# A change to a kernel

A Trainium2 kernel in raw Bass. Each change is traced through the code before it is run; then its result is given, and at the end why.

## The inputs

From the reference program:

~~~python
D_MODEL = 1024
BATCH = 1
SEQ = 1024
DEPTH = 1
DEC_BATCH = 8
DEC_SEQ = 4
PAST_LEN = 8192
PAGE_SIZE = 128
D_MIX = D_MODEL
D_CONV = D_MIX // 2
D_LRU = D_MIX - D_CONV
CONV_GROUPS = 8
LRU_HEADS = 8
LRU_HEAD_DIM = D_LRU // LRU_HEADS
CONV_WIDTH = 31
LRU_CONV_WIDTH = 4
LRU_C = 8.0
D_FF = 2816
D_PLE = 256
D_IN = 2 * D_CONV + 2 * D_LRU
EPS = 1e-6
FFN_RES_WEIGHT = 0.5
kernel_name = "hymba_conformer_rglru_macaron_step"
~~~

The reference program's inputs, by name, type and shape:

~~~text
x_prompt: float32 [1, 1024, 1024]
x_sample: float32 [8, 4, 1024]
cache_conv: float32 [1, 8, 30, 512]
state_lru_conv: float32 [1, 8, 3, 512]
state_lru_h: float32 [1, 8, 512]
p_prompt: float32 [1, 1, 1024, 256]
p_sample: float32 [1, 8, 4, 256]
ffn1_pre_g: float32 [1, 1024]
ffn1_post_g: float32 [1, 1024]
ffn1_w_gu: float32 [1, 1024, 5632]
ffn1_w_down: float32 [1, 2816, 1024]
mix_pre_g: float32 [1, 1024]
mix_post_g: float32 [1, 1024]
w_in: float32 [1, 1024, 2048]
conv_w: float32 [1, 31, 512]
conv_b: float32 [1, 512]
conv_norm_g: float32 [1, 512]
lru_conv_w: float32 [1, 4, 512]
lru_conv_b: float32 [1, 512]
lru_wa: float32 [1, 8, 64, 64]
lru_ba: float32 [1, 512]
lru_wx: float32 [1, 8, 64, 64]
lru_bx: float32 [1, 512]
lru_lambda: float32 [1, 512]
w_out: float32 [1, 1024, 1024]
ffn2_pre_g: float32 [1, 1024]
ffn2_post_g: float32 [1, 1024]
ffn2_w_gu: float32 [1, 1024, 5632]
ffn2_w_down: float32 [1, 2816, 1024]
ple_norm_g: float32 [1, 1024]
ple_w_gate: float32 [1, 1024, 1024]
ple_w_proj: float32 [1, 256, 1024]
ple_post_g: float32 [1, 1024]
~~~

## The kernel

This version passes the check below. Parts that the changes do not touch are left out, as marked.

~~~python
from contextlib import ExitStack
import concourse.bass as bass
from concourse import mybir
F32 = mybir.dt.float32
F32R = mybir.dt.float32r
ALU = mybir.AluOpType
ACT = mybir.ActivationFunctionType
P = 128
D = 1024
KT = D // P
FF = 2816
NJ = 4
# ... lines 13 to 20 left out
CH, LH = CW - 1, LW - 1
# ... lines 22 to 30 left out
G = 2
NI = FF // P // G
WIDE = 256
HALF = KT * WIDE // 2
# ... lines 35 to 38 left out
VECTORS = [("ffn1_pre_g", 8), ("ffn1_post_g", 8), ("mix_pre_g", 8), ("mix_post_g", 8),
# ... lines 40 to 45 left out
NROWS = sum(n for _, n in VECTORS)
# ... lines 47 to 50 left out
def ring_plan():
# ... lines 52 to 63 left out
    put("params")
# ... lines 65 to 126 left out
TILES = [t for _, _, t in NORMS]
# ... lines 128 to 130 left out
def square_order():
    out = []
    for i, t in enumerate(TILES):
# ... lines 134 to 136 left out
        elif i != SEAM_POST:
# ... lines 138 to 182 left out
RING, RING_N = ring_plan()
# ... lines 184 to 186 left out
def gate_at(f, i, c):
    if isinstance(i, int) and i == 0 and c == NC - 1:
        return RING["ffn", f] + (4 + KT) * c
    return RING["ffn", f] + 4 * c
def down_at(f, i, c):
    if isinstance(i, int) and i == 0 and f == 1 and c < NC - 1:
# ... lines 193 to 196 left out
def gate_tile(f, i, c, t):
    if isinstance(i, int) and (f, i) == (0, 0):
        return RING["first", c, t]
    if isinstance(i, int) and (f, i, c) == (1, 0, 2):
        return RING["ffn", f] + 4 * 2 + KT + EARLY + t
    if isinstance(i, int) and i == NI - 1:
        return RING["ffn", f] + ((0, 1, 2, 3), (4, 13, 14, 15), (16, 25, 26, 27))[c][t]
    return gate_at(f, i, c) + t
def down_tile(f, i, c, m):
    if isinstance(i, int) and (f, i, c) == (1, 0, 1) and m >= EARLY:
        return RING["ffn", f] + 4 * 3 + KT + m
    if isinstance(i, int) and i == NI - 1:
# ... lines 209 to 212 left out
def build(nc, a, out):
    ctx = ExitStack()
    with ctx:
# ... lines 216 to 234 left out
        w_hi = [tile(f"w_hi{s}", [P, KT * WIDE], F32R) for s in range(2)]
        wl_at = [at[0], at[0] + 4 * KT * WIDE]
        w_lo = [tile(f"w_lo{s}", [P, KT * WIDE], F32R) for s in range(2)]
        raw = tile("raw", [P, KT * WIDE])
# ... lines 239 to 243 left out
        ident_r = tile("ident", [P, P], F32R)
        ident = ident_r[:, :].bitcast(F32)
        ones = tile("ones", [P, 2])
        params = tile("params", [P, 3 * P])
# ... lines 248 to 257 left out
        rawd, rawd_at, _ = place("rawd", [P, G * D])
# ... lines 259 to 265 left out
        rows = place("rows", [P, 3 * P], offset=wd_at)[0]
# ... lines 267 to 318 left out
        ps_aux = ctx.enter_context(nc.psum_tensor("ps_aux", [P, 2, 512], F32))
# ... lines 320 to 335 left out
        def y_piece(c, h):
# ... lines 337 to 342 left out
            return raw[:, 512 * (h - 3):512 * (h - 3) + 512]
# ... lines 344 to 348 left out
        def vec(name, k):
            return params[:, ROW[name] + k:ROW[name] + k + 1]
# ... lines 351 to 356 left out
        def st_in(j, r0, r1):
            return params[:, 2 * P + 32 * j + r0:2 * P + 32 * j + r1]
        def sem(name):
            return ctx.enter_context(nc.semaphore(name))
# ... lines 361 to 364 left out
        psum_free = sem("psum_free")
        aux_full = sem("aux_full")
        aux_free = sem("aux_free")
        raw_in = [sem(f"raw_in{h}") for h in range(2)]
        wide_hi = sem("wide_hi")
        wide_lo = sem("wide_lo")
# ... lines 371 to 404 left out
        gw_hi_done = sem("gw_hi_done")
        gw_lo_done = sem("gw_lo_done")
        xc_done = sem("xc_done")
        xc_hi_done = sem("xc_hi_done")
        xc_lo_done = sem("xc_lo_done")
        lru_act = sem("lru_act")
        lru_gain = sem("lru_gain")
        lru_sqrt = sem("lru_sqrt")
        scan_done = sem("scan_done")
        gelu_done = sem("gelu_done")
        yb_done = sem("yb_done")
        yb_hi_done = sem("yb_hi_done")
        yb_lo_done = sem("yb_lo_done")
        cn_done = sem("cn_done")
        cn_silu = sem("cn_silu")
        yc_lo_done = sem("yc_lo_done")
        conv_out = [sem(f"conv_out{j}") for j in range(NJ)]
        states_out = sem("states_out")
        p_read = sem("p_read")
        pt_hi = sem("pt_hi")
        gate_sig = sem("gate_sig")
# ... lines 426 to 431 stand in the diff
        gu_src = [a[f"ffn{f}_w_gu"][0].rearrange("(k p) (s i n) -> s i p k n", p=P, s=2, n=WIDE)
                  for f in (1, 2)]
        down_src = [a[f"ffn{f}_w_down"][0].rearrange("(i t p) n -> i p t n", t=G, p=P)
                    for f in (1, 2)]
        win_src = a["w_in"][0].rearrange("(k p) (u n) -> u p k n", p=P, n=WIDE)
        wout_src = a["w_out"][0].rearrange("(k p) (u n) -> u p k n", p=P, n=WIDE)
        pg_src = a["ple_w_gate"][0].rearrange("(k p) (u n) -> u p k n", p=P, n=WIDE)
        IN_UNITS = [0, 2, 1, 3, 4, 5, 6, 7]
        def wide_src(v):
            if v < WIDE0["mix"]:
                return gu_src[0][v % 2, v // 2]
            if v < WIDE0["mix"] + 8:
                return win_src[IN_UNITS[v - WIDE0["mix"]]]
            if v < WIDE0["ffn2"]:
                return wout_src[(v - WIDE0["mix"]) % 4]
            if v < WIDE0["ple"]:
                v -= WIDE0["ffn2"]
                return gu_src[1][v % 2, v // 2]
            return pg_src[(v - WIDE0["ple"]) % 4]
        def wide_gain(v):
            if v < WIDE0["mix"]:
# ... lines 453 to 484 left out
        def load_rows(eng, half):
            for name, n in VECTORS[8 * half:8 * half + 8]:
                src = a[name] if name != "lru_conv_w" else a[name][0]
                eng.dma_start(rows[ROW[name]:ROW[name] + n, 0:P],
                              src.rearrange("a (k p) -> (a k) p", p=P)).then_inc(rows_in, 16)
            if half == 0:
                return
            eng.dma_start(rows[0:CW * NJ, P:2 * P],
                          a["conv_w"][0].rearrange("a (k p) -> (a k) p", p=P)).then_inc(rows_in, 16)
            eng.dma_start(st_rows[0:NB * LH, :],
                          a["state_lru_conv"][0].rearrange("b w n -> (b w) n")).then_inc(rows_in, 16)
            eng.dma_start(st_rows[NB * LH:NB * LH + NB, :], a["state_lru_h"][0]).then_inc(rows_in, 16)
        FIRST = NORM["conv", 0]
        GATED = 2 * FIRST
        LAST_GATED = AUX["i", 11] + 1 - GATED
        def aux_gated(n):
            return n - GATED + 1
        def inverse(i):
            b = 4 * (POS[i] % 2)
            return std[:, b:b + 3]
# ... lines 505 to 520 stand in the diff
                v0, d0 = WIDE0[f"ffn{f + 1}"], NI * f
                load_down(d0, down_src[f][0])
                load_wide(v0 + 2)
                load_wide(v0 + 3)
                with eng.Fori(1, NI - 1) as i:
                    load_down(i + d0, down_src[f][i])
                    load_wide(i * 2 + (v0 + 2), gu_src[f][0, i + 1])
                    load_wide(i * 2 + (v0 + 3), gu_src[f][1, i + 1])
                load_down(d0 + NI - 1, down_src[f][NI - 1])
                load_wide(v0 + 2 * NI)
                if f == 0:
                    load_wide(v0 + 2 * NI + 1)
            def store(c, h):
                q, half = h % 3, h // 3
                lo, r0, to = C * c + P * q - tokens(c, h), C * c + P * q, slice(512 * half, 512 * half + 512)
                n = P - lo
                if c == 2 and h > 2:
                    eng.wait_ge(last_rows, h - 2)
                else:
                    eng.wait_ge(psum_free, RING["y", c, h] + 1)
                if c == 2 and q == 2:
                    n = LAST - 2 * P
                    eng.dma_start(out["y_sample"].rearrange("b t n -> (b t) n")[:, to],
                                  y_piece(c, h)[lo + n:P, :]).then_inc(y_out[c], 16)
                eng.dma_start(out["y_prompt"][0, r0:r0 + n, to], y_piece(c, h)[lo:lo + n, :]
# ... lines 546 to 554 stand in the diff
                    eng.wait_ge(taps_out, 16 * 2 * NJ)
                    eng.wait_ge(toep_zero, t + 1)
                else:
                    eng.wait_ge(aux_full, AUX["conv", t - 2] + 1)
                j, s = divmod(t, CSLOT)
                for q in range(4):
                    src = toep_dram[P * j + BLK * q + CG * s:P * j + BLK * q + CG * s + CG
                                    ].rearrange("c h p n -> p (c h) n")
                    eng.dma_start(toep(t)[BLK * q:BLK * q + BLK, :, :, BLK * q:BLK * q + BLK
                                          ].rearrange("p cc b n -> p (cc b) n"), src
                                  ).then_inc(toep_in[t % 2], 16)
            load_wide(WIDE0["mix"] + 2)
            eng.wait_ge(gate_zero, 1)
            for g, name in enumerate(("lru_wa", "lru_wx")):
                w = a[name][0].rearrange("(j two) r n -> two r j n", two=2)
                for half in range(2):
                    eng.dma_start(gate_raw[64 * half:64 * half + 64, g, :, 64 * half:64 * half + 64],
                                  w[half]).then_inc(gate_in, 16)
            load_toep(0)
            load_wide(WIDE0["mix"] + 3)
            load_toep(1)
            load_wide(WIDE0["mix"] + 4)
            for t in range(2, 6):
                load_toep(t)
            load_wide(WIDE0["mix"] + 5)
            for t in range(6, 10):
                load_toep(t)
            load_wide(WIDE0["mix"] + 6)
            for t in range(10, 4 * CSLOT):
                load_toep(t)
            for v in range(WIDE0["mix"] + 7, WIDE0["mix"] + 11):
                load_wide(v)
# ... lines 587 to 591 left out
            for v in range(WIDE0["mix"] + 11, WIDE0["ffn2"] + 2):
                load_wide(v)
# ... lines 594 to 609 left out
            load_wide(WIDE0["ple"] + 1)
            for v in range(WIDE0["ple"] + 2, N_WIDE):
                load_wide(v)
# ... lines 613 to 621 left out
        def _(eng):
            eng.memset(ident[:, :], 0.0).then_inc(const_ready, 1)
# ... lines 624 to 628 left out
            eng.affine_select(out=ident_r[:, :], in_=ident[:, :], compare_op=ALU.not_equal, fill=1.0,
# ... lines 630 to 692 left out
        def _(eng):
# ... lines 694 to 703 left out
            def wide(s, k, t):
                sl = slice(k * WIDE + t * P, k * WIDE + t * P + P)
                return w_hi[s][:, sl], w_lo[s][:, sl]
            def tile_product(dst, s, t, c, mid=None, xs=(x_hi, x_lo), halves=None):
                for k in range(KT):
                    if halves is not None and k % 4 == 0:
                        eng.wait_ge(wide_lo, halves + k // 4 + 1)
# ... lines 711 to 717 left out
            def start_products(c, ts, mid=None):
                dsts = [bank(RING["first", c, t]) for t in ts]
                for k in range(KT):
                    if c == 0 and k % 4 == 0 and ts[0] != 3:
                        eng.wait_ge(wide_lo, ts[0] + k // 4 + 1)
# ... lines 723 to 731 left out
            def norm_sum(name, c):
# ... lines 733 to 737 left out
                elif i > 0:
# ... lines 739 to 741 left out
                scale = ones[:, 0:1] if TILES[i] == KT else ones[:, 1:2]
                for q in range(3):
                    t0 = min(P * q, C - P)
                    mm = eng.matmul(ps_aux[:, n % 2, q:q + 1], ssum[:, i % 2, t0:t0 + P],
                                    scale, start=True, stop=True)
                mm.then_inc(aux_full, 1)
            def norm_spread(name, c):
# ... lines 749 to 753 left out
                elif i > 0:
                    eng.wait_ge(spread_out, POS[i])
                for q in range(3):
                    t0 = min(P * q, C - P)
                    mm = eng.transpose(ps_aux[:, n % 2, t0:t0 + P],
                                       inverse(i)[:, q:q + 1].broadcast_to([P, P]), ident[:, :])
                mm.then_inc(aux_full, 1)
            def down_products(f, i, c, ms=range(KT), mid=None):
                Q = NI * NC * G * f
                eng.wait_ge(a_lo_done, i * (NC * G) + (Q + 2 * c + 2))
                for m in ms:
# ... lines 765 to 767 left out
                    for t in range(G):
                        sl = slice(t * D + m * P, t * D + m * P + P)
                        mm = passes(dst, wd_hi[:, sl], wd_lo[:, sl], a_hi(c, t),
# ... lines 771 to 774 left out
            def last_downs(f, mid):
                i, c = NI - 1, NC - 1
                done = i * (NC * G) + NI * NC * G * f + 2 * c
                def half(m, t):
# ... lines 779 to 781 left out
                    sl = slice(t * D + m * P, t * D + m * P + P)
                    mm = passes(ps[:, off % BANKS, 0:C], wd_hi[:, sl], wd_lo[:, sl],
# ... lines 784 to 796 left out
            def gate_products(f, i, c, mid=None, ts=range(4)):
                for t in ts:
                    s, h = SPECS[t]
                    by_half = isinstance(i, int) and (f, i) == (1, 0) and c == 0 and h == 0
# ... lines 801 to 806 left out
            def wide_ready(f, i, s):
                eng.wait_ge(wide_lo, i * 4 + (2 * WIDE0[f"ffn{f + 1}"] + 2 * (s + 1)))
# ... lines 809 to 839 left out
                        norm_sum(post, 1)
                    if m == 6:
                        norm_spread(post, 1)
                gate_products(f, i, 0)
                gate_products(f, i, 1, ts=(0,))
                down_ready(f, i)
                down_products(f, i, 0)
                gate_products(f, i, 1, in_gates, (1, 2, 3))
                gate_products(f, i, 2, ts=(0,))
                down_products(f, i, 1)
                gate_products(f, i, 2, in_gates, (1, 2, 3))
                last_downs(f, in_downs)
            def to_features(src, n, c, k):
                dst = bank(n)
                for q in range(3):
                    w = min(P, C - P * q)
                    mm = eng.transpose(dst[:, P * q:P * q + w],
                                       src(3 * c + q)[0:w, k * P:k * P + P], ident[0:w, 0:w])
                mm.then_inc(psum_full, 1)
            def features(c, ks):
                if c < NC:
# ... lines 861 to 871 stand in the diff
                mm = eng.transpose(dst[:, 2 * P + 32 * j:2 * P + 32 * j + 32],
# ... lines 873 to 883 stand in the diff
                        features(c + 1, (4 + k // 4,))
                def fourth(k):
                    if k in (2, 5):
                        features(c + 1, (6 + k // 4,))
                start_products(c, (0, 1), first_sums)
                features(c + 1, range(4))
                start_products(c, (2,), third)
                start_products(c, (3,), fourth)
            down_ready(0, 0)
            for c in range(NC):
                down_products(0, 0, c)
            with eng.Fori(1, NI - 1) as i:
                ffn_step(0, i)
            ffn_last(0, "post1", "pre2")
            def vg_group(c, ns, mid=None):
                dsts = [bank(RING["vg", c, n]) for n in ns]
                for k in range(KT):
                    if k % 2 == 0:
                        eng.wait_ge(x_lo_done, PAIRS * c + k // 2 + 1)
                    for dst, n in zip(dsts, ns):
                        wh, wl = wide(n // 2, k, n % 2)
# ... lines 905 to 915 left out
            def vg_part(c, ns, q):
                eng.wait_ge(x_lo_done, PAIRS * c + q + 1)
                for n in ns:
# ... lines 919 to 926 left out
                    elif (q, n) == (1, 1):
# ... lines 928 to 942 left out
            def lru_gates(x):
                j, c, t = lru_tile(x)
                for g, which in enumerate("ri"):
                    n = AUX[which, x]
                    eng.wait_ge(aux_free, aux_gated(n - 2))
                    passes(ps_aux[:, n % 2, 0:C], gw_hi[:, g, j, :], gw_lo[:, g, j, :],
# ... lines 949 to 958 left out
            def conv_begin(t):
# ... lines 960 to 963 left out
                elif t == 1:
# ... lines 965 to 971 left out
            def conv_part(t, ccs):
                j, s = divmod(t, CSLOT)
                n = AUX["conv", t]
                for cc in ccs:
                    if cc == 0:
                        conv_begin(t)
                    dst = ps_aux[:, n % 2, cc * NOUT:cc * NOUT + NOUT]
# ... lines 979 to 996 left out
            def pair_part(p, t, k):
# ... lines 998 to 1005 left out
                elif slot is not None:
                    conv_part(slot, (k,))
            for p in range(6):
                u, c = 4 + p // NC, p % NC
                if c == 0:
                    eng.wait_ge(wide_lo, 2 * (WIDE0["mix"] + u + 1))
# ... lines 1012 to 1035 left out
            for j in range(NJ):
                mm = eng.transpose(ps[0:36, n % BANKS, j * P:j * P + P], st_out[:, j, :], ident[:, :])
# ... lines 1038 to 1099 left out
            def ple_proj(c, n):
                q = n % 4
                for t in range(2):
                    dst = bank(RING["ple", c, q, 2 + t])
                    for k in range(PT):
                        sl = slice(k * D + (2 * q + t) * P, k * D + (2 * q + t) * P + P)
                        mm = passes(dst, wd_hi[:, sl], wd_lo[:, sl], a_hi(c, k),
# ... lines 1107 to 1111 left out
            def to_tokens(c, hs):
                for h in hs:
                    t0, dst = tokens(c, h), bank(RING["y", c, h], 512)
                    for k in range(4):
# ... lines 1116 to 1120 left out
                        mm = eng.transpose(dst[:, k * P:k * P + P], acc[:, kk, t0:t0 + P], ident[:, :])
                    mm.then_inc(psum_full, 1)
            def x_to_tokens(c, hs):
                for h in hs:
                    t0, dst = tokens(c, h), bank(RING["x", c, h], 512)
                    for k in range(4):
                        kk, to = 4 * (h // 3) + k, slice(k * P, k * P + P)
                        eng.matmul(dst[:, to], x_hi[:, kk, t0:t0 + P], ident_r[:, :], start=True,
                                   stop=False)
                        mm = eng.matmul(dst[:, to], x_lo[:, kk, t0:t0 + P], ident_r[:, :],
# ... lines 1131 to 1165 left out
            to_tokens(1, range(6))
            ple_gates(*PLE_SEQ[11], ts=(0,))
            to_tokens(0, range(3))
            ple_gates(*PLE_SEQ[11], ts=(1,))
            ple_proj(*PLE_SEQ[11])
            to_tokens(0, range(3, 6))
            norm_sum("post4", 2)
            to_tokens(2, range(3))
            x_to_tokens(2, range(3, 6))
            to_tokens(2, range(3, 6))
        @block.scalar
        def _(eng):
            own = [0]
            def done(ins):
                own[0] += 1
                ins.then_inc(act_own, 1)
                eng.wait_ge(act_own, own[0])
            def split_half(v, h, s=None, gain=None, last_use=None, waited=False):
                if s is None:
                    s, gain = v % 2, wide_gain(v)
                if last_use is None and v >= 2 and not waited:
                    last_use = wide_last_use(v - 2)
# ... lines 1188 to 1200 stand in the diff
                    split_half(v, h)
            def split_down(d, last_use=None):
                if last_use is not None:
                    eng.wait_ge(psum_full, last_use)
                eng.wait_ge(rawd_in, d * 16 + 16)
                eng.activation(wd_hi[:, :], rawd[:, :], ACT.Copy).then_inc(down_hi, 1)
            def square(i, m, src, src_sem=None, count=None, offset=0.0):
                if src_sem is not None:
                    eng.wait_ge(src_sem, count)
                if m == 0:
                    if i > 1:
                        eng.wait_ge(aux_full, AUX["norm", i - 2] + 1)
                    dst = ssum[:, i % 2, :]
                else:
                    n = ADD_AT[i, m]
                    if n >= SQ:
                        eng.wait_ge(add_done, n - SQ + 1)
                    dst = sq[:, n % SQ, :]
                eng.activation(dst, src, ACT.Square, bias=offset).then_inc(sq_done, 1)
            def mean(name, c):
# ... lines 1221 to 1225 left out
                eng.activation(std[:, 8:11], ps_aux[:, n % 2, 0:3], ACT.Identity, bias=eps_t[:, :]
                               ).then_inc(mean_done, 1)
            def spread(name, c):
# ... lines 1229 to 1231 left out
                eng.activation(rstd_tile(i), ps_aux[:, n % 2, 0:C], ACT.Copy).then_inc(spread_out, 1)
# ... lines 1233 to 1236 left out
            def pair_hi(c, x0, src, q):
                eng.wait_ge(x_new, x0 + PAIRS * c + q + 1)
                eng.activation(x_hi[:, 2 * q:2 * q + 2, cols(c)], src(c, 2 * q, 2), ACT.Copy
# ... lines 1240 to 1244 left out
            def silu(f, i, c, h):
# ... lines 1246 to 1248 left out
                if f or not isinstance(i, int) or i or c:
                    eng.wait_ge(prod_done, q - 1)
                eng.activation(tmp_s[:, h, :], tmp_g[:, h, :], ACT.Silu).then_inc(silu_done, 1)
            def hidden_hi(f, i, c, h):
                R, Q = RING["ffn", f], NI * NC * G * f
                eng.wait_ge(prod_done, NC * G * i + (Q + 2 * c + h + 1))
                if not isinstance(i, int) or i:
                    eng.wait_ge(psum_full, STEP * i + (R - STEP + 4 * NC + KT * (c + 1)))
                eng.activation(a_hi(c, h), tmp_a[:, h, :], ACT.Copy).then_inc(a_hi_done, 1)
            def hidden_chunk(f, i, c, next_half, hook=None):
# ... lines 1259 to 1264 left out
                last = isinstance(i, int) and (i == NI - 1 or f == 1)
# ... lines 1266 to 1275 left out
            def halves(f, i):
                def next_half(s, h):
                    V = WIDE0[f"ffn{f + 1}"]
                    if isinstance(i, int) and i == NI - 1:
                        split_half(V + 2 * NI + s, h)
                    else:
                        split_half(i * 2 + (V + 2 + s), h, s, f"ffn{f + 1}_pre_g",
                                   i * STEP + (gate_tile(f, i, 2, 1 + 2 * s) + 1))
                return next_half
            def down_hi_part(f, i):
                split_down(i + NI * f, None if isinstance(i, int) and i == 0
# ... lines 1287 to 1327 left out
                mean(pre, 0)
                post_square(f, post, 1, 3)
                post_square(f, post, 1, 4)
                hidden_hi(f, i, 2, 1)
                for m in range(5, KT):
                    post_square(f, post, 1, m)
                half(0, 1)
                spread(pre, 0)
                mean(post, 1)
                spread(post, 1)
                half(1, 0)
                pair(1, 0)
                half(1, 1)
            def feature(c, ks):
                for k in ks:
                    n = RING["xT", c, k]
                    eng.wait_ge(psum_full, n + 1)
                    eng.activation(x_hi[:, k, cols(c)], ps[:, n % BANKS, 0:C], ACT.Copy)
                    square(NORM["pre1", c], k, ps[:, n % BANKS, 0:C])
            load_x(eng, 0)
            load_rows(eng, 0)
# ... lines 1349 to 1363 stand in the diff
                    hidden_chunk(0, 0, c, None,
                                 lambda at: at == "u0" and feature(c + 1, range(4, KT)))
                else:
                    hidden_chunk(0, 0, c, halves(0, 0), lambda at: at == "g0" and down_hi_part(0, 0))
            eng.wait_ge(half_done, 1)
            eng.activation(sp[:, 1, :], sp[:, 0, :], ACT.Exp).then_inc(sp_act, 1)
            for h in range(2):
                halves(0, 0)(1, h)
            eng.wait_ge(rev_done, 2)
            for j in range(NJ):
                for half in range(2):
                    first = rev[:, j, 2 * BLK * half + BLK - 1:2 * BLK * half + BLK]
                    rows_of = bass.AP(tensor=first.tensor, offset=first.offset,
                                      ap=[first.ap[0], [-1, BLK], [1, BLK]])
                    eng.dma_start(toep_dram[P * j:P * j + P, half, :, :], rows_of
                                  ).then_inc(taps_out, 16)
            with eng.Fori(1, NI - 1) as i:
                ffn_step(0, i)
            ffn_last(0, "post1", "pre2", 0)
            def p_features(c):
                for k in range(PT):
                    n = RING["pT", c, k]
                    eng.wait_ge(psum_full, n + 1)
                    eng.activation(a_hi(c, k), ps[:, n % BANKS, 0:C], ACT.Copy
# ... lines 1388 to 1414 left out
            split_half(WIDE0["mix"] + 2, 0, waited=True)
# ... lines 1416 to 1421 left out
            split_half(WIDE0["mix"] + 2, 1, waited=True)
# ... lines 1423 to 1426 left out
            eng.activation(gw_hi[:, :, :, :], gate_raw[:, :, :, :], ACT.Copy).then_inc(gw_hi_done, 1)
            split_wide(WIDE0["mix"] + 3)
            def conv_evict(t):
# ... lines 1430 to 1434 left out
                src = ps_aux[:, n % 2, 0:CG * NOUT].rearrange("p (cc m) -> p m cc", cc=CG)
                eng.activation(zt[:, 0:SEQ // BLK, CG * s:CG * s + CG], src[:, 2 * NB:NOUT, :],
                               ACT.Copy)
                eng.activation(zt[:, SEQ // BLK:, CG * s:CG * s + CG], src[:, 0:2 * NB:2, :],
                               ACT.Copy).then_inc(aux_free, 1)
# ... lines 1440 to 1447 left out
            def lru_high(p):
                eng.wait_ge(xc_done, 2 * p + 2)
                eng.activation(xc_hi[:, :, :], xc[:, :, :], ACT.Copy).then_inc(xc_hi_done, 1)
            def lru_gates(p):
                if p:
                    eng.wait_ge(lru_mul, p)
                for x in (2 * p, 2 * p + 1):
                    j, t = lru_tile(x)[0], x % 2
                    for which, dst, bias in (("r", lru_r, "lru_ba"), ("i", lru_i, "lru_bx")):
# ... lines 1457 to 1460 left out
                        eng.activation(dst[:, t, :], ps_aux[:, n % 2, 0:C], ACT.Sigmoid,
                                       bias=vec(bias, j)).then_inc(aux_free, 1)
            def lru_decay(p):
                for x in (2 * p, 2 * p + 1):
                    j, t = lru_tile(x)[0], x % 2
                    eng.wait_ge(aux_free, aux_gated(AUX["r", x]))
                    eng.activation(lru_a(p)[:, t, :], lru_r[:, t, :], ACT.Exp, scale=sp[:, 6, j:j + 1]
                                   ).then_inc(lru_act, 1)
                for x in (2 * p, 2 * p + 1):
                    j, t = lru_tile(x)[0], x % 2
                    eng.wait_ge(lru_act, 5 * p + t + 1)
                    eng.activation(lru_r[:, t, :], lru_r[:, t, :], ACT.Tanh, scale=sp[:, 7, j:j + 1]
# ... lines 1473 to 1481 left out
            for p in range(1, 6):
# ... lines 1483 to 1486 left out
                if p == 4:
                    split_half(WIDE0["mix"] + 6, 0)
# ... lines 1489 to 1494 left out
                if p == 4:
                    split_half(WIDE0["mix"] + 6, 1)
# ... lines 1497 to 1503 left out
            def yb_hi(n):
# ... lines 1505 to 1508 left out
                eng.activation(y_hi[:, NJ + j, cols(c)], ge[:, n % 3, :], ACT.Copy
                               ).then_inc(yb_hi_done, 1)
            def conv_squares(c):
                for j in range(NJ):
                    square(NORM["conv", c], j, conv_row(j)[:, cols(c)], conv_back, 2 * NJ,
                           vec("conv_b", j))
            def conv_silu(c):
                for j in range(NJ):
                    eng.wait_ge(cn_done, NJ * c + j + 1)
                    done(eng.activation(conv_row(j)[:, cols(c)], conv_row(j)[:, cols(c)], ACT.Silu,
                                        scale=vec("conv_norm_g", j)))
                    eng.activation(y_hi[:, j, cols(c)], conv_row(j)[:, cols(c)], ACT.Copy
# ... lines 1521 to 1562 left out
            def oc_copy(c, m):
# ... lines 1564 to 1570 left out
                eng.activation(oc_tile(c, m)[:, 0, :], ps[:, n % BANKS, 0:C], ACT.Copy
# ... lines 1572 to 1623 left out
            split_half(WIDE0["ffn2"] + 1, 0)
            pre3_pair(1, 2)
            split_half(WIDE0["ffn2"] + 1, 1)
# ... lines 1627 to 1631 left out
            def first_down(c, m):
# ... lines 1633 to 1637 left out
                eng.activation(acc_tile(c, m)[:, 0, :], ps[:, n % BANKS, 0:C], ACT.Copy
# ... lines 1639 to 1684 left out
            def to_rows(what, c, hs):
                for h in hs:
                    n = RING[what, c, h]
                    if h == 3 and c == 0:
                        eng.wait_ge(wide_lo, 2 * N_WIDE)
                    eng.wait_ge(psum_full, n + 1)
                    if (what, c) == ("x", 2) and h > 2:
                        eng.activation(y_piece(c, h), ps[:, n % BANKS, :], ACT.Copy).then_inc(x_rows, 1)
                        continue
                    eng.wait_ge(psum_free, n)
                    eng.activation(y_piece(c, h), ps[:, n % BANKS, :], ACT.Copy).then_inc(psum_free, 1)
            def gained(c, ms=range(KT)):
                for b in ms:
                    m = out_tiles(c)[b]
                    z = acc[:, m, cols(c)]
                    eng.activation(z, z, ACT.Copy, scale=vec("ple_post_g", m)).then_inc(y_gain, 1)
# ... lines 1701 to 1763 left out
        def _(eng):
            own = [0]
            def mark(ins):
                own[0] += 1
                ins.then_inc(dve_own, 1)
                return own[0]
            def done(ins):
                mark(ins)
                eng.wait_ge(dve_own, own[0])
            def bank(n):
                eng.wait_ge(psum_full, n + 1)
                return ps[:, n % BANKS, 0:C]
            def bank_at(reg, n):
                eng.wait_ge(psum_full, reg + (n + 1))
                return ps[:, n % BANKS, 0:C]
            def split_tile(v, k, s=None, gain=None):
                if s is None:
                    s, gain = v % 2, wide_gain(v)
                h = k // 4
                if k % 4 == 0:
                    eng.wait_ge(wide_hi, v * 2 + (h + 1))
                    if gain is None:
                        sl = slice(h * HALF, (h + 1) * HALF)
                        eng.tensor_tensor(w_lo[s][:, sl], raw[:, sl], f32(w_hi[s][:, sl]),
                                          ALU.subtract).then_inc(wide_lo, 1)
# ... lines 1789 to 1795 stand in the diff
            def split_half(v, h):
                for k in range(4 * h, 4 * h + 4):
                    split_tile(v, k)
            def split_wide(v):
                for h in range(2):
                    split_half(v, h)
            def split_down(d):
                eng.wait_ge(down_hi, d + 1)
                eng.tensor_tensor(wd_lo[:, :], rawd[:, :], f32(wd_hi[:, :]), ALU.subtract
                                  ).then_inc(down_lo, 1)
            def add_square(i, m):
                n = ADD_AT[i, m]
                eng.wait_ge(sq_done, SQ_AT[i, m] + 1)
                if n:
                    eng.wait_ge(add_done, n)
                eng.tensor_tensor(ssum[:, i % 2, :], ssum[:, i % 2, :], sq[:, n % SQ, :],
                                  ALU.add
                                  ).then_inc(add_done, 1)
            def add_squares(name, c):
                i = NORM[name, c]
                for m in range(1, TILES[i]):
# ... lines 1817 to 1834 left out
            def apply_pair(post, c, x0, src, gain, pre, q, mid=None, lows=None):
# ... lines 1836 to 1839 left out
                n = mark(eng.tensor_tensor(two, two, r.unsqueeze(1).broadcast_to([P, 2, C]),
# ... lines 1841 to 1844 left out
                for h in range(2):
                    t = src(c, m + h)[:, 0, :]
                    n = mark(eng.scalar_tensor_tensor(t, t, gain(m + h),
# ... lines 1848 to 1860 left out
            def scaled(f, i, c, h, up):
# ... lines 1862 to 1864 left out
                if f or not isinstance(i, int) or i or c:
# ... lines 1866 to 1868 left out
            def hidden(f, i, c, h):
# ... lines 1870 to 1873 left out
                if f or not isinstance(i, int) or i or c:
# ... lines 1875 to 1882 left out
            def hidden_chunk(f, i, c, next_tile, hook=None):
                hook = hook or (lambda at: None)
                if isinstance(i, int) and i == 0:
# ... lines 1886 to 1892 left out
                last = isinstance(i, int) and (i == NI - 1 or f == 1)
# ... lines 1894 to 1905 left out
            def tiles(f, i):
                def next_tile(s, k):
                    V = WIDE0[f"ffn{f + 1}"]
                    if isinstance(i, int) and i == NI - 1:
# ... lines 1910 to 1913 left out
            def down(f, i, c, m):
                off = down_tile(f, i, c, m)
                src = bank_at(i * STEP, off)
                if isinstance(i, int) and i == 0:
# ... lines 1918 to 1942 left out
            def ffn_last(f, post, pre, x0):
# ... lines 1944 to 1951 left out
                def low(c):
                    hidden_lo(f, i, c, 0)
                    hidden_lo(f, i, c, 1)
# ... lines 1955 to 1962 left out
                low(0)
# ... lines 1964 to 1973 left out
                low(1)
# ... lines 1975 to 2002 left out
                for k in range(KT):
                    tiles(f, i)(0, k)
                for m in (2, 3, 4):
                    down(f, i, 2, m)
                pair(1, 0)
                down(f, i, 2, 5)
                for k in range(4):
                    tiles(f, i)(1, k)
                down(f, i, 2, 6)
                down(f, i, 2, 7)
                if f == 1:
                    return
                pair_low(pre, 1, x0, acc_tile, 0)
                for k in range(4, KT):
                    tiles(f, i)(1, k)
                    add_square(NORM[post, 2], k - 3)
            def p_features(c):
                for k in range(PT):
                    n = RING["pT", c, k]
                    eng.wait_ge(pt_hi, PT * c + k + 1)
# ... lines 2023 to 2033 stand in the diff
            def constants():
                lam = params[:, ROW["lru_lambda"]:ROW["lru_lambda"] + NJ]
                done(eng.tensor_scalar(sp[:, 2, :], lam, -1.0, None, ALU.mult))
                eng.tensor_tensor(sp[:, 0, :], sp[:, 2, :], lam, ALU.min).then_inc(half_done, 1)
                for f in range(2):
                    g0 = ROW[f"ffn{f + 1}_post_g"]
                    done(eng.tensor_scalar(half_g[:, KT * f:KT * f + KT], params[:, g0:g0 + KT], 0.5,
                                           None, ALU.mult))
            def reverse_taps():
                done(eng.memset(rev[:, :, :], 0.0))
                taps = params[:, P:P + CW * NJ].rearrange("p (t j) -> p j t", j=NJ)
                eng.tensor_copy(rev[:, :, BLK - 1:BLK - 1 + CW], taps[:, :, ::-1]
                                ).then_inc(rev_done, 1)
                eng.tensor_copy(rev[:, :, 2 * BLK:2 * BLK + CW - 1], taps[:, :, CW - 2::-1]
                                ).then_inc(rev_done, 1)
            def softplus():
                eng.wait_ge(sp_act, 1)
                done(eng.tensor_scalar(sp[:, 3, :], sp[:, 1, :], 2.0, None, ALU.add))
                done(eng.reciprocal(sp[:, 4, :], sp[:, 3, :]))
                done(eng.tensor_tensor(sp[:, 3, :], sp[:, 1, :], sp[:, 4, :], ALU.mult))
# ... lines 2054 to 2056 left out
                    done(eng.tensor_tensor(sp[:, 5, :], sp[:, 5, :], sp[:, 4, :], ALU.mult))
                    done(eng.tensor_scalar(sp[:, 5, :], sp[:, 5, :], 1.0 / d, None, ALU.add))
                done(eng.tensor_tensor(sp[:, 5, :], sp[:, 5, :], sp[:, 3, :], ALU.mult))
                done(eng.tensor_scalar(sp[:, 2, :], sp[:, 2, :], 0.0, None, ALU.max))
                done(eng.scalar_tensor_tensor(sp[:, 5, :], sp[:, 5, :], 2.0, sp[:, 2, :], ALU.mult,
                                              ALU.add))
                done(eng.tensor_scalar(sp[:, 6, :], sp[:, 5, :], -8.0, None, ALU.mult))
                done(eng.tensor_scalar(sp[:, 7, :], sp[:, 5, :], 8.0, None, ALU.mult))
            def low(c, k):
                n = RING["xT", c, k]
                eng.wait_ge(sq_done, SQ_AT[NORM["pre1", c], k] + 1)
                eng.tensor_tensor(x_lo[:, k, cols(c)], ps[:, n % BANKS, 0:C],
                                  f32(x_hi[:, k, cols(c)]), ALU.subtract
                                  ).then_inc(psum_free, 1)
            def low_and_sum(c, ks):
                for k in ks:
                    low(c, k)
                    if k:
                        add_square(NORM["pre1", c], k)
            def behind_gates(c, at):
                if at == "g1":
# ... lines 2078 to 2094 stand in the diff
                hidden_chunk(0, 0, c, None, lambda at: behind_gates(c + 1, at))
            hidden_chunk(0, 0, 2, tiles(0, 0), lambda at: at == "g0" and split_down(0))
            constants()
            down_sums(0, 0)
            softplus()
            reverse_taps()
            with eng.Fori(1, NI - 1) as i:
                ffn_step(0, i)
            ffn_last(0, "post1", "pre2", 0)
            glu_n = [0]
            def parts(c):
                return C if c < 2 else LAST
            def new_tokens(j):
                return gsrc[j % 2][:, SEQ:].rearrange("p (b t) -> p b t", b=NB)[:, :, 0:DEC]
            def put_g(c, j, src, r, op_in1=None):
                w = parts(c)
                ins = eng.tensor_tensor(gsrc[j % 2][:, C * c:C * c + w], src[:, 0:w],
                                        r[:, 0:w], ALU.mult)
                if c == 2:
                    ins = eng.tensor_tensor(
                        new_tokens(j),
                        src[:, w:C].rearrange("p (b t) -> p b t", b=NB),
                        r[:, w:C].rearrange("p (b t) -> p b t", b=NB), ALU.mult)
                ins.then_inc(psum_free, 1)
# ... lines 2119 to 2128 left out
            def glu_mult(k, c, j):
# ... lines 2130 to 2132 left out
                ins = eng.tensor_tensor(dst, dst, glu[:, k % 2, 0:w], ALU.mult)
                if c == 2:
                    dst = new_tokens(j)
                    ins = eng.tensor_tensor(
                        dst, dst, glu[:, k % 2, w:C].rearrange("p (b t) -> p b t", b=NB), ALU.mult)
                ins.then_inc(glu_done, 1)
# ... lines 2139 to 2179 left out
            split_half(WIDE0["mix"] + 2, 1)
# ... lines 2181 to 2225 left out
            def lru_front(x):
# ... lines 2227 to 2230 left out
                if c == 0:
                    mark(eng.memset(ux_p[:, t, 0:LH], 0.0))
                    mark(eng.tensor_copy(
# ... lines 2234 to 2240 left out
                ins = eng.tensor_tensor(ux_p[:, t, LH:LH + w], src[:, 0:w], r[:, 0:w], ALU.mult)
                if c == 2:
                    ins = eng.tensor_tensor(
                        ux_s[:, t, :, LH:LH + DEC], src[:, w:C].rearrange("p (b t) -> p b t", b=NB),
                        r[:, w:C].rearrange("p (b t) -> p b t", b=NB), ALU.mult)
                ins.then_inc(psum_free, 1)
# ... lines 2247 to 2249 left out
                for tap in range(LW):
                    wt = params[:, ROW["lru_conv_w"] + tap * NJ + j:][:, 0:1]
# ... lines 2252 to 2257 left out
                    for dst, s_ in pieces:
                        if tap == 0:
                            ins = eng.tensor_scalar(dst, s_, wt, vec("lru_conv_b", j), ALU.mult,
                                                    ALU.add)
                        else:
                            ins = eng.scalar_tensor_tensor(dst, s_, wt, dst, ALU.mult, ALU.add)
                        if tap < LW - 1:
                            mark(ins)
                ins.then_inc(xc_done, 1)
# ... lines 2267 to 2289 left out
            def lru_scan(x):
# ... lines 2291 to 2297 left out
                ins = eng.tensor_tensor_scan(hs[:, j, C * c:C * c + w], lru_a(x // 2)[:, t, 0:w],
                                             lru_i[:, t, 0:w], first, ALU.mult, ALU.add)
                if c == 2:
                    mark(ins)
                    for b in range(NB):
                        o = LAST + DEC * b
                        ins = eng.tensor_tensor_scan(
                            hs[:, j, C * c + o:C * c + o + DEC], lru_a(x // 2)[:, t, o:o + DEC],
                            lru_i[:, t, o:o + DEC], st_in(j, 24 + b, 25 + b), ALU.mult, ALU.add)
                    done(ins)
                    n_st = LH + NB * LH
                    eng.tensor_copy(st_out[:, j, n_st:n_st + 1], hs[:, j, SEQ - 1:SEQ])
                    ins = eng.tensor_copy(
                        st_out[:, j, n_st + 1:n_st + 1 + NB],
                        hs[:, j, SEQ:TOK].rearrange("p (b t) -> p b t", b=NB)[:, :, DEC - 1])
                ins.then_inc(scan_done, 1)
# ... lines 2314 to 2319 left out
            for p in range(1, 6):
# ... lines 2321 to 2328 left out
                if p == 4:
                    split_half(WIDE0["mix"] + 6, 0)
# ... lines 2331 to 2334 left out
                if p == 4:
                    split_half(WIDE0["mix"] + 6, 1)
# ... lines 2337 to 2355 left out
            def conv_scale(c):
                r = rstd("conv", c)
                for j in range(NJ):
                    eng.scalar_tensor_tensor(conv_row(j)[:, cols(c)], conv_row(j)[:, cols(c)],
                                             vec("conv_b", j), r, ALU.add, ALU.mult
# ... lines 2361 to 2425 left out
            mix_gain = lambda m: vec("mix_post_g", m)
# ... lines 2427 to 2500 left out
            def finish(c, q):
                apply_pair("post4", c, None, acc_tile, lambda m: vec("ple_post_g", m), None, q)
# ... lines 2503 to 2519 left out
            split_half(WIDE0["ple"] + 1, 1)
# ... lines 2521 to 2588 left out
def kernel(**inputs):
# ... lines 2590 to 2593 left out
    arrays, ins, outs = {}, {}, {}
    for name in _INS:
        arr = _np.ascontiguousarray(inputs[name])
        arrays[f"in_{name}_dram"] = arr
        ins[name] = nc.dram_tensor(f"in_{name}_dram", arr.shape, mybir.dt.from_np(arr.dtype),
                                   kind="ExternalInput").ap()
    for i, (name, shape) in enumerate(_OUTS):
        outs[name] = nc.dram_tensor(f"out_{i}_dram", shape, F32, kind="ExternalOutput").ap()
    build(nc, ins, outs)
    r = _run(nc, [arrays], core_ids=[0])
    return tuple(r.results[0][f"out_{i}_dram"] for i in range(len(_OUTS)))
~~~

## The check

Each version is built for the chip and then run in the instruction-level simulator with its race detector on. The run must end, and the outputs must be finite and agree with the reference within bounds. A version can fail by a data race, a semaphore race, a deadlock, NaN or inf, wrong values, a read of memory that it has not written, or a refusal by the build. The simulator fills memory that was never written with NaN and refuses most reads of bytes that still belong to an earlier tile.

## Change 1, to the kernel above

~~~diff
--- before.py
+++ after.py
@@ -426,6 +426,8 @@
         y_fin = sem("y_fin")
         y_gain = sem("y_gain")
         last_rows = sem("last_rows")
+        gains_full = sem("gains_full")
+        gains_out = sem("gains_out")
         x_rows = sem("x_rows")
         y_out = [sem(f"y_out{c}") for c in range(NC)]
         block = ctx.enter_context(nc.Block())
@@ -505,16 +507,19 @@
         @block.sync
         def _(sp_eng):
             eng = sp_eng
-            def load_wide(v, src=None):
+            def load_wide(v, src=None, ahead=False):
                 src = wide_src(v) if src is None else src
+                to = rawd if ahead else raw
                 for h in range(2):
-                    if not isinstance(v, int) or v > 0:
+                    if not ahead and (not isinstance(v, int) or v > 0):
                         eng.wait_ge(wide_lo, v * 2 + (h - 1))
-                    eng.dma_start(raw[:, h * HALF:(h + 1) * HALF].rearrange(
+                    eng.dma_start(to[:, h * HALF:(h + 1) * HALF].rearrange(
                         "p (k n) -> p k n", n=WIDE), src[:, 4 * h:4 * h + 4]
                         ).then_inc(raw_in[h], 16)
             def load_down(d, src):
-                if not isinstance(d, int) or d > 0:
+                if isinstance(d, int) and d == 0:
+                    eng.wait_ge(wide_lo, 4)
+                else:
                     eng.wait_ge(down_lo, d)
                 eng.dma_start(rawd[:, :].rearrange("p (t n) -> p t n", t=G), src).then_inc(rawd_in, 16)
             def ffn_loads(f):
@@ -546,9 +551,9 @@
                               ).then_inc(y_out[c], 16)
             load_rows(eng, 1)
             load_wide(0)
+            load_wide(1, ahead=True)
             load_x(eng, 1)
             load_x(eng, 2)
-            load_wide(1)
             ffn_loads(0)
             def load_toep(t):
                 if t < 2:
@@ -861,11 +866,17 @@
                     eng.wait_ge(x_read[c], 48 + 16 * (c == 2))
                     for k in ks:
                         to_features(piece, RING["xT", c, k], c, k)
+            def turn(count):
+                for n in range(count):
+                    eng.transpose(ps_aux[:, n % 2, 0:P], ident[:, :], ident[:, :])
             eng.wait_ge(const_ready, 6)
+            turn(26)
             features(0, range(4))
+            turn(16)
             eng.wait_ge(rows_in, 16 * (len(VECTORS) + 3))
             dst = bank(RING["params"], 512)
-            eng.transpose(dst[:, 0:NROWS], rows[0:NROWS, 0:P], ident[0:NROWS, 0:NROWS])
+            eng.transpose(ps_aux[:, 1, 0:NROWS], rows[0:NROWS, 0:P], ident[0:NROWS, 0:NROWS]
+                          ).then_inc(gains_full, 1)
             eng.transpose(dst[:, P:P + CW * NJ], rows[0:CW * NJ, P:2 * P],
                           ident[0:CW * NJ, 0:CW * NJ])
             for j in range(NJ):
@@ -873,11 +884,12 @@
                                    st_rows[0:32, j * P:j * P + P], ident[0:32, 0:32])
             mm.then_inc(psum_full, 1)
             features(0, range(4, KT))
+            turn(22)
             for c in range(NC):
                 def first_sums(k):
-                    if k == 4:
+                    if k == (4 if c else 5):
                         norm_sum("pre1", c)
-                    if k == 6:
+                    if k == (6 if c else KT - 1):
                         norm_spread("pre1", c)
                 def third(k):
                     if k in (2, 5):
@@ -1188,13 +1200,14 @@
                 if last_use is not None and h == 0:
                     eng.wait_ge(psum_full, last_use)
                 eng.wait_ge(raw_in[h], v * 16 + 16)
+                unit = rawd if isinstance(v, int) and v == 1 else raw
                 if gain is None:
                     sl = slice(h * HALF, (h + 1) * HALF)
                     eng.activation(w_hi[s][:, sl], raw[:, sl], ACT.Copy).then_inc(wide_hi, 1)
                     return
                 for k in range(4 * h, 4 * h + 4):
                     sl = slice(k * WIDE, (k + 1) * WIDE)
-                    ins = eng.activation(w_hi[s][:, sl], raw[:, sl], ACT.Copy, scale=vec(gain, k))
+                    ins = eng.activation(w_hi[s][:, sl], unit[:, sl], ACT.Copy, scale=vec(gain, k))
                 ins.then_inc(wide_hi, 1)
             def split_wide(v):
                 for h in range(2):
@@ -1349,15 +1362,15 @@
             eng.wait_ge(const_ready, 6)
             eng.activation(std[:, 7:8], ones[:, 0:1], ACT.Silu)
             feature(0, range(4))
-            eng.wait_ge(psum_free, RING["params"] + 1)
+            eng.wait_ge(gains_out, 1)
             split_half(0, 0)
             split_half(0, 1)
             feature(0, range(4, KT))
+            eng.wait_ge(psum_free, RING["params"] + 1)
             split_half(1, 0)
+            split_half(1, 1)
             for c in range(NC):
                 mean("pre1", c)
-                if c == 0:
-                    split_half(1, 1)
                 spread("pre1", c)
                 if c < 2:
                     feature(c + 1, range(4))
@@ -1789,7 +1802,8 @@
                 if gain is None:
                     return
                 sl = slice(k * WIDE, (k + 1) * WIDE)
-                ins = eng.scalar_tensor_tensor(w_lo[s][:, sl], raw[:, sl], vec(gain, k),
+                unit = rawd if isinstance(v, int) and v == 1 else raw
+                ins = eng.scalar_tensor_tensor(w_lo[s][:, sl], unit[:, sl], vec(gain, k),
                                                f32(w_hi[s][:, sl]), ALU.mult, ALU.subtract)
                 if k % 4 == 3:
                     ins.then_inc(wide_lo, 1)
@@ -2023,11 +2037,15 @@
                     eng.tensor_tensor(a_lo(c, k), ps[:, n % BANKS, 0:C],
                                       f32(a_hi(c, k)), ALU.subtract
                                       ).then_inc(psum_free, 1)
+            def gains():
+                eng.wait_ge(gains_full, 1)
+                eng.tensor_copy(params[:, 0:NROWS], ps_aux[:, 1, 0:NROWS]
+                                ).then_inc(gains_out, 1)
             def vectors():
                 eng.wait_ge(psum_full, RING["params"] + 1)
                 src = ps[:, RING["params"] % BANKS, :]
                 width = 2 * P
-                n = mark(eng.tensor_copy(params[:, 0:NROWS], src[:, 0:NROWS]))
+                eng.wait_ge(gains_out, 1)
                 n = mark(eng.tensor_copy(params[:, P:P + CW * NJ], src[:, P:P + CW * NJ]))
                 eng.tensor_copy(params[:, width:3 * P], src[:, width:3 * P]).then_inc(psum_free, 1)
                 eng.wait_ge(dve_own, n)
@@ -2078,17 +2096,19 @@
                     low_and_sum(c, range(6))
                 if at == "u0":
                     low_and_sum(c, (6, 7))
-            for k in range(4):
+            for k in range(3):
                 low(0, k)
+            gains()
+            low(0, 3)
             vectors()
             add_square(0, 1)
             split_half(0, 0)
             split_half(0, 1)
+            add_square(0, 2)
+            add_square(0, 3)
             for k in range(4, KT):
                 low(0, k)
-                add_square(0, k - 2)
-            add_square(0, 6)
-            add_square(0, 7)
+                add_square(0, k)
             split_half(1, 0)
             split_half(1, 1)
             for c in range(2):
~~~

### Trace

1. The diff, in order.
- New semaphores `gains_full` and `gains_out`.
- `load_wide` gains `ahead`: target `rawd` in place of `raw`, no `wide_lo` wait, and still `.then_inc(raw_in[h], 16)`.
- `load_down(0)` now waits `wide_lo` >= 4.
- `load_wide(1, ahead=True)` moves directly behind `load_wide(0)`.
- PE: `turn(26)`, `turn(16)` and `turn(22)` transposes into `ps_aux` banks 0 and 1. The gain rows are transposed into `ps_aux[:, 1, 0:NROWS]`. For c = 0 the norm hooks move to k = 5 and k = 7.
- ACT: unit 1 is read from `rawd`; waits on `gains_out` and on `psum_free` are placed anew; `split_half(1, 1)` comes before `mean`.
- DVE: `split_tile` reads `rawd` for v = 1; `gains()` sits between `low(0, 2)` and `low(0, 3)`; the adds are reordered.

2. Space and operands. Only two semaphores are new. The `turn` output is fp32 into PSUM with fp32 `ident` operands, 128 columns, inside one 2 KiB bank. `gains` is a DVE read of PSUM into SBUF with one PSUM input. These are legal.

3. `rawd` contents and reuse. Unit 1 needs 2 * HALF = 2048 fp32 columns; `rawd` is [P, G * D] = 2048. Its readers are ACT `unit[:, sl]` and DVE `scalar_tensor_tensor`, both under `v == 1`. Is `load_down(0)` able to overwrite it early? DVE increments `wide_lo` at k = 3 and k = 7 of units 0 and 1, so they give 1, 2, 3, 4. The value 4 means DVE has finished unit 1, and its `wide_hi` waits place ACT before that. This closes the reuse. What else is placed on `rawd`'s bytes stands in lines left out.

4. `load_wide(2)` into `raw`. It waits 2 * 2 + h - 1 = 3 for h = 0 and 4 for h = 1. `raw` was last read by unit 0, done at `wide_lo` 2, so the overwrite is ordered.

5. `raw_in` counts. Formerly `load_wide(1)` waited `wide_lo` >= 1 for h = 0 and >= 2 for h = 1. Those values came only after ACT and DVE had consumed the unit 0 half, so its DMA had landed before the second DMA was issued. With `ahead`, `if not ahead and (...)` skips that wait. The SP queue then issues unit 0 h 0, unit 0 h 1, unit 1 h 0 and unit 1 h 1 with nothing between them. `raw_in[0]` receives 16 from unit 0 and 16 from unit 1.

6. Can ACT's wait for unit 0 be met by unit 1? `split_half(0, 0)` executes `eng.wait_ge(raw_in[h], v * 16 + 16)`, that is >= 16. The DMA page of the Trainium skill says a DMA's 16 increments come from engines that finish independently, that completion is not FIFO per issuing engine, and that two DMAs in flight on one semaphore can pass such a wait before the first has landed. For example, 15 increments from unit 0 and one from unit 1 give 16 while one engine's share of `raw` is still missing. `raw_in[1]` has the same fault. Does the new `gains_out` wait order it? That comes from PE and DVE on `rows_in` data and says nothing of either wide DMA. `rows_in` and `x_read` do not cover them either. The suspicion stands: different unordered increments can meet one wait.

7. `ps_aux` bank 1. `gains()` reads `ps_aux[:, 1, 0:NROWS]` after `gains_full`. PE goes on to `features(0, range(4, KT))` and then `turn(22)`, whose n = 1 trip writes `ps_aux[:, 1, 0:P]`. What orders that write behind the read? `vectors` frees RING["params"] after four `low` calls, so its index is 4 and the later xT tiles are 5 to 8. `ps_aux` takes two of the eight banks, so BANKS is at most 6. The loop step of 4 * 3 + 8 * 3 = 36 with static `off % BANKS` requires a divisor of 36, so 6 fits. Reusing a bank at n = 8 then needs `psum_free` >= 3, which `low(0, 2)` supplies just before `gains()`. The body of `bank` on PE is left out, but a ring wait of that form does not cover `gains`. PE waits on neither `gains_out` nor anything after it before `turn(22)`. This is a second fault, a possible data race with a same-bank conflict.

8. Deadlock through the reordered sums. ACT's first four features issue squares 0 to 3, as before. ACT then waits `gains_out`, which DVE gives after `low(0, 2)` and `gains_full`; `gains_full` needs only `rows_in` and PE's earlier work. DVE's `split_half(0, ·)` waits `wide_hi` 1 and 2 from ACT, which follow. `add_square(0, 2)` and `(0, 3)` use squares already issued. For k = 4 to 7, each low waits its own square; squares wait only on earlier adds, and the adds are now issued sooner relative to `low(0, 4)`. No cycle appears.

9. Norm hooks for c = 0. ACT issues `mean` after `split_half(1, 1)`, which needs `raw_in` 32 and `psum_free` 5. PE's `norm_sum` at k = 5 needs the seven adds, which DVE issues before `split_half(1, 0)`. `start_products(0, (0, 1))` waits `wide_lo` only up to 2, so unit 1 does not hold PE back before `norm_spread`. `norm_spread` at k = 7 waits on work that DVE and ACT reach without PE. This closes.

10. New reads of `params`. ACT reads gains behind `gains_out`; DVE reads them behind `wide_hi`, itself behind `gains_out`. `vectors` waits `gains_out` before continuing, in place of the removed `mark`. The later columns are held by `psum_free` >= 5 on ACT before `split_half(1, 0)`. These are ordered.

11. Weighing. The `raw_in` fault exists on every schedule: both DMAs are issued at the start, and ACT's first weight wait, at value 16, cannot tell them apart. The `ps_aux` overwrite comes slightly later, after the second group of features, and rests partly on a ring wait not printed. The forecast is a semaphore race on `raw_in`, with the bank 1 race as the nearest alternative.

Verdict before the run: it fails with a semaphore race (chance of passing: 7 in 100).

### Result

The version failed with a data race.

~~~text
PsumBankConflict: PSUM bank conflict (core 0): PE WRITE(ps_aux) and the earlier DVE READ(ps_aux) both use PSUM bank 7, partitions 0-31, and nothing orders them: the earlier instruction is DVE instruction #4 and engine PE is only synchronized with DVE instructions through #3.
Prior Instruction I-9667 : DVE TensorCopy wait:S[gains_full]>=1 out=[dt.float32@params_63_set:[[384, 128], [1, 104]]] in=[dt.float32@ps_aux_set+512:[[1024, 128], [1, 104]]]  update:S[gains_out]++1
Current Instruction I-806 :  PE Matmult out=[dt.float32@ps_aux_set+512:[[1024, 128], [1, 128]]] in=[dt.float32@ident_61_set:[[128, 128], [1, 128]], dt.float32@ident_61_set:[[128, 128], [1, 128]]] start_tensor_calc=True stop_tensor_calc=True is_transpose=True tile_size=(128, 128) tile_position=(0, 0) 
~~~

## Trying a fix

Step 7 found this: I-9667 is `gains()` reading PSUM bank 7, I-806 a `turn(22)` trip, with PE covering DVE only through #3, not #4. PE needs `gains_out` before `turn(22)`. Step 6's separate `raw_in` ambiguity also needs unit 0 landed before unit 1 is issued.

~~~diff
--- before.py
+++ after.py
@@ -512,5 +512,7 @@
                 to = rawd if ahead else raw
                 for h in range(2):
-                    if not ahead and (not isinstance(v, int) or v > 0):
+                    if ahead:
+                        eng.wait_ge(raw_in[h], v * 16)
+                    elif not isinstance(v, int) or v > 0:
                         eng.wait_ge(wide_lo, v * 2 + (h - 1))
                     eng.dma_start(to[:, h * HALF:(h + 1) * HALF].rearrange(
@@ -885,4 +887,5 @@
             mm.then_inc(psum_full, 1)
             features(0, range(4, KT))
+            eng.wait_ge(gains_out, 1)
             turn(22)
             for c in range(NC):
~~~

`gains_out` orders every later PE write to `ps_aux` behind the DVE read; `gains()` needs nothing after `turn(22)`, so no cycle appears. The SP wait at 16 puts unit 1's increments behind unit 0's, and no count changes; unit 1 still enters `rawd` before unit 0 is split. SP now holds `load_x` 1 and 2 until unit 0 lands, which is harmless to order. Left-out aliases of `rawd` remain the chief risk; a pass is likely. Chance of passing: 77 in 100.

The patched version passed the check.

The pass shows that the two hunks suffice together; neither ran alone, so the `raw_in` hunk is unproven, and the patched version was not run on a chip. The patch cures the bank conflict. It gives up unit 1's load overlapping unit 0's, half by half, and holds both `load_x` calls; placing the ahead load after them would spare these. "unit 1 still enters `rawd` before unit 0 is split" is not guaranteed: ACT may split once unit 0 lands. Nor does the `raw_in` ambiguity need unit 0 landed before unit 1 is issued: semaphores of unit 1's own, with the later counts adjusted, would also remove it.

## Why change 1 failed

The Trainium skill's PSUM page gives the rule: two engines on one bank and quadrant need an order between them, because nothing arbitrates. Before the change the gain rows went through the ring's params bank, which `psum_free` hands back after the DVE copy, and no `turn` existed.

A chip would be exposed too: overlap raises `PSUM_COLLISION` and mostly gives wrong reads, and a write that came first would replace the gains with identity columns.

The trace in hindsight. Step 11 went wrong. Step 7 had found this pair with the right count, but step 11 wrote that the overwrite "comes slightly later" than the `raw_in` wait. That order was assumed. In the printed code ACT runs `eng.wait_ge(gains_out, 1)` before `split_half(0, 0)`, so its `raw_in` wait follows the `gains()` read, whereas PE in the failing version needs neither wait to reach `turn(22)`.

Step 11 also discounted step 7 for an unprinted ring wait, although step 7 had argued that such a wait reaches only `low(0, 2)`, which the message's #3 confirms.

Step 9 says `norm_spread` depends on work reached "without PE". That is false: `mean` reads `ps_aux`, which PE's `norm_sum` writes. That comes at k = 5, before k = 7, so no cycle follows.

Step 6's fault is sound by the code: unit 1's increments were ordered neither after ACT's wait nor after the increments it counted. The patched version orders them after the latter. No run shows whether the checker would have reported it.

To carry over. When a change adds accesses to a PSUM bank and quadrant that another engine also uses, look for waits, direct or through other engines, that put the later access behind the earlier one's completion. Before ranking two faults, trace which engine can reach its access without the other's waits.
